# A change to a kernel

A Trainium2 kernel in Tile. Each change is traced through the code before it is run; then its result is given, and at the end why.

## The inputs

From the reference program:

~~~python
D_MODEL = 1024
BATCH = 1
SEQ = 256
DEPTH = 4
N_MIXERS = 3
HEAD_DIM = 64
RMS_EPS = 1e-6
NSA_HEADS = 16
NSA_GROUPS = 4
NSA_REP = NSA_HEADS // NSA_GROUPS
NSA_KV = NSA_GROUPS * HEAD_DIM
CMP_BLOCK = 32
CMP_STRIDE = 16
CMP_HIDDEN = 256
SLC_BLOCK = 64
SLC_TOPK = 16
WINDOW = 512
WIN_QBLOCK = 128
NSA_Q_CHUNK = 64
NSA_IN = NSA_HEADS * HEAD_DIM + 6 * NSA_KV + 3 * NSA_HEADS
NSA_SPLITS = [NSA_HEADS * HEAD_DIM + i * NSA_KV for i in range(7)]
MOBA_HEADS = 16
MOBA_BLOCK = 256
MOBA_TOPK = 3
MOBA_Q_CHUNK = 32
CONV_WIDTH = 3
D_FF = -(-8 * D_MODEL // (3 * 256)) * 256
kernel_name = "hybrid_nsa_moba_shortconv_trunk"
_drawn_inputs = setup_inputs
def setup_inputs(seed: int = 0) -> dict:
    key = jax.random.key(seed)
    ks = jax.random.split(key, 20)
    f32 = jnp.float32
    n_a = (DEPTH + 2) // 3
    n_b = (DEPTH + 1) // 3
    n_c = DEPTH // 3
    def w(k, shape, fan_in):
        return jax.random.normal(k, shape, f32) * (fan_in ** -0.5)
    def gain(k, shape):
        return 1.0 + 0.02 * jax.random.normal(k, shape, f32)
    return {
        "x": jax.random.normal(ks[0], (BATCH, SEQ, D_MODEL), f32),
        "norm_mix": gain(ks[1], (DEPTH, D_MODEL)),
        "norm_ffn": gain(ks[2], (DEPTH, D_MODEL)),
        "norm_final": gain(ks[3], (D_MODEL,)),
        "ffn_w_gate": w(ks[4], (DEPTH, D_MODEL, D_FF), D_MODEL),
        "ffn_w_up": w(ks[5], (DEPTH, D_MODEL, D_FF), D_MODEL),
        "ffn_w_down": w(ks[6], (DEPTH, D_FF, D_MODEL), D_FF),
        "nsa_w_in": w(ks[7], (n_a, D_MODEL, NSA_IN), D_MODEL),
        "nsa_w_out": w(ks[8], (n_a, NSA_HEADS * HEAD_DIM, D_MODEL), NSA_HEADS * HEAD_DIM),
        "nsa_cmp_pos_k": 0.1 * jax.random.normal(ks[9], (n_a, CMP_BLOCK, HEAD_DIM), f32),
        "nsa_cmp_pos_v": 0.1 * jax.random.normal(ks[10], (n_a, CMP_BLOCK, HEAD_DIM), f32),
        "nsa_cmp_k_w1": w(ks[11], (n_a, CMP_BLOCK * HEAD_DIM, CMP_HIDDEN), CMP_BLOCK * HEAD_DIM),
        "nsa_cmp_k_w2": w(ks[12], (n_a, CMP_HIDDEN, HEAD_DIM), CMP_HIDDEN),
        "nsa_cmp_v_w1": w(ks[13], (n_a, CMP_BLOCK * HEAD_DIM, CMP_HIDDEN), CMP_BLOCK * HEAD_DIM),
        "nsa_cmp_v_w2": w(ks[14], (n_a, CMP_HIDDEN, HEAD_DIM), CMP_HIDDEN),
        "moba_w_in": w(ks[15], (n_b, D_MODEL, 3 * MOBA_HEADS * HEAD_DIM), D_MODEL),
        "moba_w_out": w(ks[16], (n_b, MOBA_HEADS * HEAD_DIM, D_MODEL), MOBA_HEADS * HEAD_DIM),
        "conv_w_in": w(ks[17], (n_c, D_MODEL, 3 * D_MODEL), D_MODEL),
        "conv_w": w(ks[18], (n_c, CONV_WIDTH, D_MODEL), CONV_WIDTH),
        "conv_w_out": w(ks[19], (n_c, D_MODEL, D_MODEL), D_MODEL),
    }
def setup_inputs(seed=0):
    import zlib
    import numpy as np
    out = dict(_drawn_inputs(seed))
    spreads = {}
    factors = {'norm_final': 3.001, 'nsa_cmp_pos_k': 6.399}
    for name, (base, spread) in spreads.items():
        noise = np.random.default_rng([zlib.crc32(name.encode()), seed]).standard_normal(out[name].shape)
        drawn = base * np.exp(spread * noise) if base else spread * noise
        out[name] = __import__('jax').numpy.asarray(drawn.astype(out[name].dtype))
    for name, factor in factors.items():
        out[name] = (out[name] * factor).astype(out[name].dtype)
    return out
~~~

## The kernel

This version passes the check below. Parts that the changes do not touch are left out, as marked.

~~~python
from contextlib import ExitStack
import numpy as np
import concourse.bass as bass
import concourse.tile as tile
from concourse import mybir
from concourse.masks import make_identity
F32 = mybir.dt.float32
F32R = mybir.dt.float32r
AF = mybir.ActivationFunctionType
OP = mybir.AluOpType
AX = mybir.AxisListType
PSUM = bass.MemoryType.PSUM
P = 128
D = 1024
S = 256
KT = D // P
NT = S // P
DFF = 2816
FT = DFF // P
DH = 64
EPS = 1e-6
QSCALE = 0.125
NEG = -3.0e38
PART = 8
LAYERS = range(4)
AHEAD = 5
RAW_BUFS = 4
W_BUFS = 5
PR_BUFS = 4
FF_BUFS = 24
ROW_BUFS = 7
PT_BUFS = 5
PS_BUFS = {"A": 4, "B": 3, "C": 1}
NSA_ORDER = ("A K0 q K3 F q F K1 F q F E G K2 q C c0 s D q s T t0 V q s T P q P s T P q T s "
             "c1 s P T t1 s P T s P T P T P").split()
MOBA_ORDER = ("V0 k q k q s k q T s k P q T s k P q T s V1 P T k q s P k T q s P k T q s P T s P O T O O P "
              "O O O O O O O O").split()
OUT_STEPS = [(range(4), range(5)), (range(4), [5]), ([4], range(6)), (range(4), [6]), ([4], [6]), ([5], range(7)),
             (range(4), [7]), ([4], [7]), ([5], [7]), ([6], range(8)), ([7], range(8))]
LO = {"V": "vp", "q": "vp", "nsa_out": "p", "moba_out": "vvvp", "G": "vvp", "K": "vp", "A": "vp", "moba_q": "p", "moba_V": "vp", "moba_k": "vvvp"}
HI = {"q": "aav", "A": "aav", "G": "aav", "K": "av", "nsa_out": "a", "moba_out": "v", "moba_k": "avv", "moba_V": "aav", "moba_q": "avv", "V": "a"}
OUT_BANKS = "AAAB"
CMP_BANK = "B"
GELU = "vector"
CONE = "vector"
NPAIR = 8
NCMP = 15
TANH_C = 0.7978845608028654
class Kernel:
    def __init__(self, ctx, tc, ap):
        self.tc, self.nc, self.ap = tc, tc.nc, ap
        self.const = ctx.enter_context(tc.tile_pool(name="const", bufs=1))
        self.wp = ctx.enter_context(tc.tile_pool(name="wp", bufs=3))
        self.work = ctx.enter_context(tc.tile_pool(name="work", bufs=2))
        self.ps = ctx.enter_context(tc.tile_pool(name="ps", bufs=2, space=PSUM))
        self.pos = 0
# ... lines 57 to 62 left out
    def uid(self, s):
        self.n += 1
        return f"{s}_{self.n}"
    def sb(self, shape, tag, dt=F32, bufs=2):
        return self.work.tile(shape, dt, tag=tag, name=self.uid(tag), bufs=bufs)
    def ff(self, shape, dt=F32R):
        return self.work.tile(shape, dt, tag="ff", name=self.uid("ff"), bufs=FF_BUFS)
    def row(self):
        return self.sb([P, S], "row", bufs=ROW_BUFS)
    def bank(self, tag):
        return self.ps.tile([P, 512], F32, tag=tag, name=self.uid("ps" + tag), bufs=PS_BUFS[tag])
    def load_part(self, q, cut=1):
        t = self.wp.tile([P, PART * P], F32, tag="raw", name=f"raw{q}", bufs=RAW_BUFS)
        n = PART * P // cut
        for i in range(cut):
            self.nc.sync.dma_start(t[:, i * n:(i + 1) * n], self.ap["w"][q, :, i * n:(i + 1) * n])
        self.raw[q] = t
    def split_part(self, q):
        nc = self.nc
        if self.names[q] == "F":
            t = self.wp.tile([P, PART * P], F32, tag="whi", name=f"wf{q}", bufs=W_BUFS)
# ... lines 84 to 86 left out
        if q not in self.raw:
            self.load_part(q)
        src = self.raw.pop(q)
        hi = self.wp.tile([P, PART * P], F32R, tag="whi", name=f"whi{q}", bufs=W_BUFS)
        lo = self.wp.tile([P, PART * P], F32R, tag="wlo", name=f"wlo{q}", bufs=W_BUFS)
        lo_eng, hi_eng = (e.get(self.names[q], d) for e, d in ((LO, "v"), (HI, "a")))
        eng = {"p": nc.gpsimd, "v": nc.vector}[lo_eng[q % len(lo_eng)]]
        copy = {"a": nc.scalar.copy, "v": nc.vector.tensor_copy}[hi_eng[q % len(hi_eng)]]
        n = PART * P // (2 if q < 4 else 1)
        for o in range(0, PART * P, n):
            c = slice(o, o + n)
            copy(hi[:, c], src[:, c])
            eng.tensor_tensor(out=lo[:, c], in0=src[:, c], in1=hi[:, c].bitcast(F32), op=OP.subtract)
        self.parts[q] = (hi, lo)
    def take(self, n=1):
        q, o = divmod(self.pos, PART)
        assert o + n <= PART
        for x in range(q, min(q + AHEAD, self.nblk)):
            if x not in self.parts:
                self.split_part(x)
        self.pos += n
        hi, lo = self.parts[q]
        return hi[:, o * P:(o + n) * P], lo[:, o * P:(o + n) * P]
    def mm3(self, out, wt, act, first, last):
        mm = self.nc.tensor.matmul
        mm(out, wt[0], act[0], start=first, stop=False)
        mm(out, wt[0], act[1], start=False, stop=False)
        mm(out, wt[1], act[0], start=False, stop=last)
    def group_wide(self, outs, acts, ks=range(KT)):
        mm = self.nc.tensor.matmul
        last = (FT if len(acts) == FT else KT) - 1
        todo = [(k, o) for k in ks for o in outs]
        while todo:
            size = min(PART - self.pos % PART, len(todo))
            run = [(k, o, self.take()) for k, o in todo[:size]]
            todo = todo[size:]
            if not todo and self.sums is None:
                self.rms_sums()
            def high(of):
                for k, o, w in of:
                    mm(o, w[0], acts[k].rearrange("p i s -> p (i s)"), start=(k == 0), stop=(k == last))
            high(x for x in run if x[0] < last)
            for k, o, w in run:
                mm(o[:, :S], w[1], acts[k][:, 0, :], start=False, stop=False)
            high(x for x in run if x[0] == last)
    def group(self, outs, acts):
        n = len(acts)
        for k, a in enumerate(acts):
            if k == n - 1 and self.sums is None:
                self.rms_sums()
            for o in outs:
                self.mm3(o, self.take(), (a[:, 0, :], a[:, 1, :]), k == 0, k == n - 1)
    def split(self, dst, src):
        self.nc.scalar.copy(dst[:, 0], src)
        self.nc.vector.tensor_tensor(out=dst[:, 1], in0=src, in1=dst[:, 0].bitcast(F32), op=OP.subtract)
    def prep(self, k, norm):
        nc = self.nc
        h = self.h[k]
        g = self.gain[:, norm, k:k + 1]
        if k == 0:
            self.at = [None] * KT
            self.scaled_rows = []
            self.ssq = None
        if norm < 8:
            a = self.work.tile([P, 2, S], F32R, tag="at", name=self.uid("at"), bufs=8)
# ... lines 152 to 154 left out
        else:
            hg = self.row()
            nc.vector.tensor_scalar(hg, h, g, None, op0=OP.mult)
            self.scaled_rows.append(hg)
        if k == 0:
            self.ssq = self.sb([P, S], "ssq", bufs=1)
            nc.scalar.activation(self.ssq, h, AF.Square)
            return
        sq = self.row()
        nc.scalar.activation(sq, h, AF.Square)
        if k < KT - 1:
            nc.gpsimd.tensor_tensor(out=self.ssq, in0=self.ssq, in1=sq, op=OP.add)
        else:
            self.sq = sq
    def turn_rows(self, k):
        if k == 0:
            self.turned = [[self.bank(c) for _ in range(NT)] for c in "AB"]
        for t in range(NT):
            c = slice(k % 4 * P, (k % 4 + 1) * P)
            self.nc.tensor.transpose(self.turned[k // 4][t][:, c], self.scaled_rows[k][:, t * P:(t + 1) * P],
                                     self.ident)
    def rms_sums(self):
        nc = self.nc
        pt = self.sums = self.bank("C" if self.norm == 8 else "B")
        for t in range(NT):
            c = slice(t * P, (t + 1) * P)
            nc.tensor.matmul(pt[:, t:t + 1], self.ssq[:, c], self.ones, start=True, stop=False)
            nc.tensor.matmul(pt[:, t:t + 1], self.sq[:, c], self.ones, start=False, stop=True)
    def rms_tokens(self):
        nc = self.nc
        v = self.sb([P, NT], "var")
        nc.vector.tensor_scalar(v, self.sums[:, :NT], 1.0 / D, EPS, op0=OP.mult, op1=OP.add)
        self.rstd = self.sb([P, NT], "rstd")
        nc.gpsimd.tensor_tensor(out=self.rstd, in0=v, in1=self.mhalf, op=OP.pow)
    def rms_rows(self):
        nc = self.nc
        pb = self.bank("B")
        for t in range(NT):
            nc.tensor.transpose(pb[:, t * P:(t + 1) * P], self.rstd[:, t:t + 1].to_broadcast([P, P]), self.ident)
        self.rb = self.sb([P, S], "rb", bufs=1)
        nc.vector.tensor_copy(self.rb, pb[:, :S])
    def begin(self, norm):
        self.norm, self.sums, self.rstd, self.rb = norm, None, None, None
        self.late = []
        return self.at
    def project(self, puts, at):
        ps = [self.bank("AABB"[i])[:, :S] for i in range(len(puts))]
        self.group(ps, at)
        self.late += zip(puts, ps)
        if self.rstd is None:
            self.rms_tokens()
            return
        if self.rb is None:
            self.rms_rows()
        for put, p in self.late:
            put(p)
        self.late = []
    def out_step(self, step, acts, norm):
        if step == 0:
            self.outs = {}
        cols, ks = OUT_STEPS[step]
        for m in cols:
            if m not in self.outs:
                self.outs[m] = self.bank("AAAABBAA"[m])
        self.group_wide([self.outs[m] for m in cols], acts, ks)
        if ks[-1] == KT - 1:
            self.put_out([self.outs[m] for m in cols], cols[0], norm)
    def put_out(self, ps, m, norm):
        for i, p in enumerate(ps):
            h = self.h[m + i]
            self.nc.vector.tensor_tensor(out=h, in0=p[:, :S], in1=h, op=OP.add)
            self.nc.vector.tensor_tensor(out=h, in0=p[:, S:], in1=h, op=OP.add)
        for i in range(len(ps)):
            self.prep(m + i, norm)
        if norm == 8:
            for k in range(max(m - 4, 0), m + len(ps) - 4):
                self.turn_rows(k)
    def out_proj(self, acts, norm):
        m = 0
        for n in (4, 1, 1, 1, 1):
            ps = [self.bank(OUT_BANKS[i]) for i in range(n)]
            self.group_wide(ps, acts, range(len(acts)))
            self.put_out(ps, m, norm)
            m += n
    def normed(self, k, norm):
        nc = self.nc
        if k % 2 == 0:
            self.pair = self.sb([P, 2, 2, S], "pt", F32R, bufs=PT_BUFS)
        a, x = self.pair[:, k % 2], self.row()
        nc.vector.scalar_tensor_tensor(x, self.h[k], self.gain[:, norm, k:k + 1], self.rb, op0=OP.mult, op1=OP.mult)
        self.split(a, x)
        return a
    def ffn(self, norm):
        nc = self.nc
        hs, at, final = [], self.begin(norm), []
        def half(dst, p, scale):
            nc.scalar.copy(dst, p[:, S:])
            nc.vector.tensor_tensor(out=dst, in0=p[:, :S], in1=dst, op=OP.add)
            if scale:
                nc.vector.tensor_tensor(out=dst, in0=dst, in1=self.rb, op=OP.mult)
        def act(pg, pu, scale):
            gu = self.sb([P, 2, S], "gu")
            sg, hf = self.row(), self.row()
            half(gu[:, 0, :], pg, scale)
            nc.scalar.activation(sg, gu[:, 0, :], AF.Silu)
            half(gu[:, 1, :], pu, scale)
            nc.vector.tensor_tensor(out=hf, in0=sg, in1=gu[:, 1, :], op=OP.mult)
            h2 = self.ff([P, 2, S])
            self.split(h2, hf)
            hs.append(h2)
        def products(f, a):
            p = [self.bank(c) for c in ("AA", "CB", "AA", "AA", "BB")[f - 2 if f < 4 else 2 + f % 3]]
            for o in p:
                self.group_wide([o], a)
            return p
        ps = [self.bank(c) for c in "AABB"]
        self.group_wide(ps, at)
        self.rms_tokens()
        p = products(2, at)
        self.rms_rows()
        for f in range(2):
# ... lines 276 to 283 left out
        self.out_proj(hs, norm + 1)
    def scaled(self, p):
        f = self.row()
        self.nc.vector.tensor_tensor(out=f, in0=p, in1=self.rb, op=OP.mult)
        return f
    def values(self, at, put):
        ws = [self.take(4) for _ in range(KT)]
        ps = [self.bank("A") for _ in range(NT)]
        mm = self.nc.tensor.matmul
        for k, a in enumerate(at):
            if k == KT - 1 and self.sums is None:
                self.rms_sums()
            for t, p in enumerate(ps):
                s = slice(t * P, (t + 1) * P)
                mm(p, a[:, 0, s], ws[k][0], start=(k == 0), stop=False)
                mm(p, a[:, 0, s], ws[k][1], start=False, stop=False)
                mm(p, a[:, 1, s], ws[k][0], start=False, stop=(k == KT - 1))
        if self.rstd is None:
            self.rms_tokens()
        for t, p in enumerate(ps):
            put(t, p)
    def softmax(self, cols, gates):
        nc = self.nc
        pr = self.sb([P, 3 * S], "pr", bufs=PR_BUFS)
        mn = self.sb([P, 4], "mn", bufs=3)
        den = self.sb([P, 4], "den", bufs=3)
        rc = self.sb([P, 4], "rc", bufs=3)
        for j, (src, c) in enumerate(cols):
            n = c.stop - c.start
            nc.vector.tensor_tensor_reduce(pr[:, c], src, self.mask[:, S - n:], -QSCALE, 3.0e38, OP.add, OP.min,
                                           mn[:, j:j + 1])
        for j, (src, c) in enumerate(cols):
            nc.scalar.activation(pr[:, c], pr[:, c], AF.Exp, bias=mn[:, j:j + 1],
                                 scale=-1.0, accum_out=den[:, j:j + 1])
        nc.vector.reciprocal(rc, den)
        for j, (src, c) in enumerate(cols):
            nc.gpsimd.tensor_scalar(pr[:, c], pr[:, c], rc[:, j:j + 1], gates[j], op0=OP.mult, op1=OP.mult)
        return pr
    def steps(self, order, does):
        n = {}
        for step in order:
            k = step[0]
            n[k] = int(step[1:]) if step[1:] else n.get(k, -1) + 1
            does[k](n[k])
    def put_keys(self, dst, p):
        nc = self.nc
        f = self.scaled(p)
        for i in range(2):
            r = slice(i * DH, (i + 1) * DH)
            nc.scalar.copy(dst[r, 0, i, :], f[r])
            nc.vector.tensor_tensor(out=dst[r, 1, i, :], in0=f[r], in1=dst[r, 0, i, :].bitcast(F32), op=OP.subtract)
    def pad_keys(self):
        for kt in self.keys:
            for a in range(2):
                self.nc.gpsimd.memset(kt[(1 - a) * DH:(2 - a) * DH, :, a, :].bitcast(F32), 0.0)
    def moba(self, norm):
        nc, at = self.nc, self.begin(norm)
        mm = nc.tensor.matmul
        v = [[], []]
        def put_values(t, p):
            r = self.rstd[:, t:t + 1]
            for c in range(2):
                x = self.ff([P, 2, S])
                src = p[:, c * S:(c + 1) * S]
                nc.scalar.activation(x[:, 0, :], src, AF.Identity, scale=r)
                nc.vector.scalar_tensor_tensor(x[:, 1, :], src, r, x[:, 0, :].bitcast(F32), op0=OP.mult,
                                               op1=OP.subtract)
                v[t].append(x)
        qs, outs, prs, pend = [], [], [], []
        def project_k(p):
            self.project([lambda x: self.put_keys(self.keys[p % 4], x)], at)
        def project_q(p):
            q = self.ff([P, 2, S])
            self.project([lambda x: self.split(q, self.scaled(x))], at)
            qs.append(q)
        def scores(p):
            q, kt = qs[p], self.keys[p % 4]
            s = []
            for t in range(NT):
                n = (t + 1) * P
                o = self.bank("A")[:, :2 * n].rearrange("p (a s) -> p a s", a=2)
                c = slice(t * P, (t + 1) * P)
                mm(o, q[:, 0, c], kt[:, 0, :, :n], start=True, stop=False)
                mm(o, q[:, 1, c], kt[:, 0, :, :n], start=False, stop=False)
                mm(o, q[:, 0, c], kt[:, 1, :, :n], start=False, stop=True)
                s.append(o)
            cols = [(s[t][:, i], slice((t + i) * S if t else i * P, (t + i + 1) * S if t else (i + 1) * P))
                    for t in range(NT) for i in range(2)]
            prs.append(self.softmax(cols, [1.0] * 4))
        def turn(p):
            pr = prs[p]
            b0, b1 = self.bank("B"), self.bank("B")
# ... lines 376 to 380 left out
            t0 = self.sb([P, 2, 512], "pt", F32R, bufs=PT_BUFS)
            t1 = self.sb([P, 2, S], "pt", F32R, bufs=PT_BUFS)
            self.split(t0, b0)
            self.split(t1, b1[:, :S])
            pend.append((t0, t1))
        def weigh(p):
            t0, t1 = pend[p]
            o = self.bank("C")
# ... lines 389 to 394 left out
            for i in range(2):
                r = slice(i * DH, (i + 1) * DH)
                src = o[r, i * S:(i + 1) * S]
                nc.scalar.copy(d[r, 0, :], src)
                nc.vector.tensor_tensor(out=d[r, 1, :], in0=src, in1=d[r, 0, :].bitcast(F32), op=OP.subtract)
            outs.append(d)
        self.steps(MOBA_ORDER, {"V": lambda _: self.values(at, put_values), "k": project_k, "q": project_q,
                                "s": scores, "T": turn, "P": weigh, "O": lambda n: self.out_step(n, outs, norm + 1)})
    def nsa(self, j, norm):
        nc, at = self.nc, self.begin(norm)
        mm = nc.tensor.matmul
        w2 = self.sb([P, 2, 2, P], "w2", bufs=1)
        nc.sync.dma_start(w2, self.ap["w2"][j])
        pos = self.sb([P, 2, 16], "pos", bufs=1)
        nc.sync.dma_start(pos, self.ap["cpos"][j])
        xs = [self.sb([P, 656], "pt", bufs=PT_BUFS) for _ in range(2)]
        for a in range(2):
            nc.gpsimd.memset(xs[a][:, 512:], 0.0)
            x = xs[a][:, 512:640].rearrange("p (r c) -> p r c", c=16)
            for i in range(2):
                nc.vector.tensor_copy(x[:, :, i], pos[:, a, 8 * i:8 * i + 8])
        def put_raw(a, gp):
            def put(p):
                f = self.scaled(p)
                for i in range(2):
                    src = f[i * DH:(i + 1) * DH].rearrange("p (c r i) -> p i r c", i=2, r=8)
                    o = (2 * gp + i) * P
                    dst = xs[a][:, o:o + P].rearrange("p (r c) -> p r c", c=16)
                    nc.vector.tensor_copy(dst[:DH], src[:, 0])
                    nc.scalar.copy(dst[DH:], src[:, 1])
            return put
        def project_raw(_):
            self.project([put_raw(a, gp) for a in range(2) for gp in range(2)], at)
        def put_keys(b, gp):
            def put(p):
                f = self.scaled(p)
                for i in range(2):
                    kk = self.keys[2 * gp + i]
                    r, o = slice(i * DH, (i + 1) * DH), slice((1 - i) * DH, (2 - i) * DH)
                    nc.scalar.copy(kk[r, 0, b, :], f[r])
                    nc.scalar.copy(kk[o, 0, b, :], f[r])
                    for eng, d in ((nc.vector, r), (nc.gpsimd, o)):
                        eng.tensor_tensor(out=kk[d, 1, b, :], in0=f[r], in1=kk[r, 0, b, :].bitcast(F32),
                                          op=OP.subtract)
            return put
        gates = self.sb([P, NT, 48], "gates", bufs=1)
        def put_gates(p):
            f = self.scaled(p)
            pg = self.bank("B")
            for t in range(NT):
                nc.tensor.transpose(pg[:, t * P:(t + 1) * P], f[:, t * P:(t + 1) * P], self.ident)
            nc.scalar.activation(gates, pg[:, :S].rearrange("p (t c) -> p t c", t=NT)[:, :, 80:], AF.Exp, scale=-1.0)
            nc.vector.tensor_scalar(gates, gates, 1.0, None, op0=OP.add)
            nc.vector.reciprocal(gates, gates)
        qs = []
        def project_q(_):
            q = self.ff([P, 2, S])
            def put(p):
                f = self.scaled(p)
                for i in range(2):
                    r, o = slice(i * DH, (i + 1) * DH), slice((1 - i) * DH, (2 - i) * DH)
                    nc.scalar.copy(q[r, i, :], f[r])
                    nc.vector.tensor_tensor(out=q[o, i, :], in0=f[r], in1=q[r, i, :].bitcast(F32), op=OP.subtract)
            self.project([put], at)
            qs.append(q)
        hidden, vc, zk = [], [], self.zk
        pc = []
        def compress(n):
            if n == 0:
                pc.append(self.bank("B")[:, :320].rearrange("p (n c) -> p n c", n=4))
            for jj in range(4 * n, 4 * n + 4):
                w = self.take(4)[0]
                for i in range(4):
                    a, hf = divmod(i, 2)
                    x = xs[a]
                    src = bass.AP(tensor=x.tensor, offset=x.offset + jj % 8 * 16 + jj // 8,
                                  ap=[list(x.ap[0]), [P, 5], [1, 16]])
                    mm(pc[0][:, 2 * hf + a], w[:, i * P:(i + 1) * P], src, start=(jj == 0 and i == 0),
                       stop=(jj == 15), skip_group_check=True)
# ... lines 474 to 488 left out
        def compress_keys(_):
            gt = hidden[0]
            pk = self.bank("B")
            for i in range(2):
                mm(pk[:, :DH], w2[:, 0, i, :], gt[:, i, :DH], start=(i == 0), stop=(i == 1))
            src = pk[:, :DH].rearrange("p (g c) -> p g c", g=4)
            nc.scalar.copy(zk[:, :, 112:128], src)
            nc.vector.tensor_tensor(out=zk[:, :, 240:256], in0=src, in1=zk[:, :, 112:128].bitcast(F32), op=OP.subtract)
        def compress_values(_):
# ... lines 498 to 512 left out
            for g in range(4):
                x, o = vc[g], g * P
                for r in range(4):
                    rows = slice(r * 32, (r + 1) * 32)
                    nc.scalar.copy(x[rows, r, :DH], pv[rows, o:o + DH])
                    nc.vector.tensor_tensor(out=x[rows, r, DH:], in0=pv[rows, o + DH:o + P],
                                            in1=x[rows, r, :DH].bitcast(F32), op=OP.subtract)
        ptc = self.sb([P, 4, S], "ptc", F32R, bufs=1)
        phs = []
        def compressed(gp):
            p = self.bank(CMP_BANK)
            for i in range(8):
                q = qs[4 * gp + i // 2][:, i % 2, :]
                for n, c in enumerate((112, 240)):
                    mm(p[:, :S], zk[:, 2 * gp + i // 4, c - 16 * i:c - 16 * i + P], q, start=(i == 0 and n == 0),
                       stop=(i == 7 and n == 1))
            sc = self.row()
            nc.scalar.copy(sc, p[:, :S])
            pq = self.bank(CMP_BANK)
            for t in range(NT):
                nc.tensor.transpose(pq[:, t * P:(t + 1) * P], sc[:, t * P:(t + 1) * P], self.ident)
            pc = self.row()
            p3 = pc.rearrange("p (h c) -> p h c", c=16)
            nc.vector.tensor_tensor(out=pc, in0=pq[:, :S], in1=self.cneg, op=OP.add)
            mx = self.sb([P, 16], "cmx")
            bc = mx[:, :, None].to_broadcast([P, 16, 16])
            nc.vector.tensor_reduce(out=mx, in_=p3, op=OP.max, axis=AX.X)
            nc.vector.tensor_tensor(out=p3, in0=p3, in1=bc, op=OP.subtract)
            nc.scalar.activation(pc, pc, AF.Exp, scale=QSCALE)
            getattr(nc, CONE).tensor_tensor(out=pc, in0=pc, in1=self.cone, op=OP.mult)
            nc.vector.tensor_reduce(out=mx, in_=p3, op=OP.add, axis=AX.X)
            nc.vector.tensor_scalar(mx, mx, 1e-30, None, op0=OP.max)
            nc.vector.reciprocal(mx, mx)
            m2 = mx.rearrange("p (t h) -> p t h", t=NT)
            nc.vector.tensor_tensor(out=m2, in0=m2, in1=gates[:, :, 8 * gp:8 * gp + 8], op=OP.mult)
            nc.vector.tensor_tensor(out=p3, in0=p3, in1=bc, op=OP.mult)
            ph = self.sb([P, 16, 2, 16], "ph", F32R, bufs=1)
            nc.scalar.copy(ph[:, :, 0, :], p3)
            nc.vector.tensor_tensor(out=ph[:, :, 1, :], in0=p3, in1=ph[:, :, 0, :].bitcast(F32), op=OP.subtract)
            phs.append(ph)
        def turn_compressed(gp):
            ph = phs[gp]
            pf = ph.bitcast(F32).rearrange("p (t g r) i c -> p t g (r i c)", t=NT, g=2)
            pt = self.bank(CMP_BANK)
            for g in range(2):
                for t in range(NT):
                    nc.tensor.transpose(pt[:, g * S + t * P:g * S + (t + 1) * P], pf[:, t, g, :], self.ident)
            nc.scalar.copy(ptc[:, 2 * gp:2 * gp + 2, :], pt.rearrange("p (g s) -> p g s", g=2))
        v = [[], []]
        def put_values(t, p):
            r = self.rstd[:, t:t + 1]
            for b in range(2):
                v[t].append([])
                for gp in range(2):
                    x = self.ff([P, 2, 3, DH])
                    o = b * S + gp * P
                    src = p[:, o:o + P].rearrange("p (g d) -> p g d", g=2)
                    nc.scalar.activation(x[:, :, 0::2, :], src[:, :, None, :].to_broadcast([P, 2, 2, DH]),
                                         AF.Identity, scale=r)
                    nc.vector.scalar_tensor_tensor(x[:, :, 1, :], src, r, x[:, :, 0, :].bitcast(F32), op0=OP.mult,
                                                   op1=OP.subtract)
                    v[t][b].append(x.rearrange("p g i d -> p g (i d)"))
        def scores(p):
            kk = self.keys[p // 2]
            s0 = self.bank("A").rearrange("p (i b s) -> p i b s", i=2, b=2)
            s1 = [self.bank("A").rearrange("p (b s) -> p b s", b=2) for _ in range(2)]
            for i in range(2):
                for n in range(2):
                    mm(s0[:, i], qs[p][:, i, :P], kk[:, n, :, :P], start=(n == 0), stop=(n == 1))
            for i in range(2):
                for n in range(2):
                    mm(s1[i], qs[p][:, i, P:], kk[:, n], start=(n == 0), stop=(n == 1))
            prs.append([])
            for i in range(2):
                cols = [(s0[:, i, b], slice(b * P, (b + 1) * P)) for b in range(2)]
                cols += [(s1[i][:, b], slice((1 + b) * S, (2 + b) * S)) for b in range(2)]
                h = 2 * p + i
                g = [gates[:, t, 16 * (b + 1) + h:16 * (b + 1) + h + 1] for t in range(2) for b in range(2)]
                prs[p].append(self.softmax(cols, g))
        prs, pend, outs = [], [], []
        def turn(p):
            b0, b1 = [self.bank("B") for _ in range(2)], self.bank("B")
            for i, pr in enumerate(prs[p]):
# ... lines 596 to 602 left out
                x = self.sb([P, 2, 512], "pt", F32R, bufs=PT_BUFS)
                self.split(x, b0[b])
                t0.append(x)
            t1 = self.sb([P, 2, 512], "pt", F32R, bufs=PT_BUFS)
            self.split(t1, b1)
            pend.append((t0, t1))
        def weigh(p):
            g, (t0, t1) = p // 2, pend[p]
            o = self.bank("C")
# ... lines 612 to 628 left out
            d = self.ff([P, 2, S])
            self.split(d, f)
            outs.append(d)
        def project_keys(i):
            self.project([put_keys(i // 2, i % 2)], at)
        self.steps(NSA_ORDER, {
            "A": project_raw, "K": project_keys, "G": lambda _: self.project([put_gates], at),
            "F": compress, "E": activate, "C": compress_keys, "D": compress_values, "q": project_q,
            "c": compressed, "s": scores,
            "V": lambda _: self.values(at, put_values), "t": turn_compressed, "T": turn, "P": weigh})
        self.out_proj(outs, norm + 1)
    def conv(self, norm):
        nc, at = self.nc, self.begin(norm)
        outs = []
        def puts(c):
            cg, y = self.row(), self.row()
            zt = self.sb([P, 2 * S], "gu")
            nc.gpsimd.memset(zt[:, :2], 0.0)
            z = zt[:, 2:S + 2]
            def put_c(x):
                nc.vector.tensor_tensor(out=cg, in0=x, in1=self.rb, op=OP.mult)
                nc.gpsimd.tensor_tensor(out=cg, in0=cg, in1=self.rb, op=OP.mult)
            def put_u(x):
                nc.vector.tensor_tensor(out=z, in0=x, in1=cg, op=OP.mult)
                cw = self.cw
                nc.vector.tensor_scalar(y, z, cw[:, c, 2:3], None, op0=OP.mult)
                nc.vector.scalar_tensor_tensor(y, zt[:, 1:S + 1], cw[:, c, 1:2], y, op0=OP.mult, op1=OP.add)
                nc.vector.scalar_tensor_tensor(y, zt[:, 0:S], cw[:, c, 0:1], y, op0=OP.mult, op1=OP.add)
                nc.gpsimd.tensor_tensor(out=y, in0=y, in1=self.rb, op=OP.mult)
            def put_b(x):
                f = self.row()
                nc.vector.tensor_tensor(out=f, in0=x, in1=y, op=OP.mult)
                d = self.ff([P, 2, S])
                self.split(d, f)
                outs.append(d)
            return put_c, put_u, put_b
        for c in range(KT):
            if c == 0:
                self.project(puts(c), at)
            else:
                for put in puts(c):
                    self.project([put], at)
        self.out_proj(outs, norm + 1)
    def run(self):
        nc, const, ap = self.nc, self.const, self.ap
        self.gain = const.tile([P, 9, KT], F32, tag="gain", name="gain")
        nc.scalar.dma_start(self.gain, ap["gain"])
        self.h = []
        x = const.tile([P, KT, S], F32, tag="h", name="h")
# ... lines 678 to 680 left out
        for k in range(0, KT, 2):
            nc.sync.dma_start(x[:, k:k + 2, :], ap["xt"][:, k:k + 2, :])
            q = k // 4
            if k % 4 == 0:
                self.raw[q] = self.wp.tile([P, PART * P], F32, tag="raw", name=f"raw{q}", bufs=RAW_BUFS)
# ... lines 686 to 689 left out
        def load(name, shape):
            t = const.tile(shape, F32, tag=name, name=name)
            nc.sync.dma_start(t, ap[name])
            return t
        self.mask = load("mask", [P, S])
        self.cneg = load("cneg", [P, S])
        self.cone = load("cone", [P, S])
        self.cw = load("cw", [P, KT, 3])
        self.ident = const.tile([P, P], F32, tag="ident", name="ident")
        make_identity(nc, self.ident)
        self.ones = const.tile([P, 1], F32, tag="ones", name="ones")
        nc.vector.memset(self.ones, 1.0)
        warm = const.tile([P, 1], F32, tag="warm", name="warm")
        nc.scalar.activation(warm, self.ones, AF.Exp)
        self.mhalf = const.tile([P, NT], F32, tag="mhalf", name="mhalf")
        nc.vector.memset(self.mhalf, -0.5)
        self.keys = [const.tile([P, 2, 2, S], F32R, tag=f"keys{i}", name=f"keys{i}") for i in range(4)]
        self.zk = const.tile([P, 4, 368], F32R, tag="zk", name="zk")
# ... lines 708 to 736 left out
def wide_tiles(w, cols):
    k, n = w.shape[0] // P, len(cols) // P
    return w[:, cols].reshape(k, P, n, P).transpose(0, 2, 1, 3).reshape(k * n, P, P)
def stream():
    r = lambda a, n: np.arange(a, a + n)
    s = []
    def add(step, name, j, cols, rows=r(0, D)):
        s.append((step, name, j, rows, cols))
    def out(name, j, step, n=D):
        for cols in [r(0, 512)] + [r(m * P, P) for m in range(4, KT)]:
            add(step, name, j, cols, r(0, n))
    def pieces(m, name, j, step):
        cols, ks = (np.concatenate([r(x * P, P) for x in of]) for of in OUT_STEPS[m])
        add(step, name, j, cols, ks)
    for i in LAYERS:
        j = i // 3
        n = {}
        if i % 3 == 0:
            for step in NSA_ORDER:
                k = step[0]
                n[k] = m = int(step[1:]) if step[1:] else n.get(k, -1) + 1
                cols = {"A": r(1024, 512), "K": r(1536 + m // 2 * 512 + m % 2 * P, P), "G": r(2480, P),
                        "V": np.concatenate([r(1792, 256), r(2304, 256)]), "q": r(m * P, P)}.get(k)
                if k == "F":
                    add(k, "nsa_cmp_w1", j, r(0, 512), r(m * 512, 512))
                elif cols is not None:
                    add(k, "nsa_w_in", j, cols)
            out("nsa_w_out", j, "nsa_out")
        elif i % 3 == 1:
            for step in MOBA_ORDER:
                k = step[0]
                n[k] = m = int(step[1:]) if step[1:] else n.get(k, -1) + 1
                cols = {"V": r(2048 + m * 512, 512), "k": r(1024 + m * P, P), "q": r(m * P, P)}.get(k)
                if k == "O":
                    pieces(m, "moba_w_out", j, "moba_out")
                elif cols is not None:
                    add("moba_" + k, "moba_w_in", j, cols)
        else:
# ... lines 775 to 784 left out
    return s
def tiles(x):
    x = dict(x)
    x["ffn_gate_up"] = np.concatenate([x["ffn_w_gate"], x["ffn_w_up"]], axis=2)
    x["nsa_cmp_w1"] = np.concatenate([x["nsa_cmp_k_w1"], x["nsa_cmp_v_w1"]], axis=2)
    ts = []
    for _, name, j, rows, cols in stream():
        ts.append(wide_tiles(x[name][j][rows], cols))
    t = np.concatenate(ts)
    assert t.shape[0] % PART == 0
    return np.ascontiguousarray(t.reshape(-1, PART, P, P).transpose(0, 2, 1, 3)).reshape(-1, P, PART * P)
# ... lines 796 to 817 left out
def kernel(**inputs):
# ... lines 819 to 822 left out
    for name, a in layout({k: np.asarray(v) for k, v in inputs.items()}).items():
        a = np.ascontiguousarray(a)
        arrays[f"in_{name}"] = a
        ap[name] = nc.dram_tensor(f"in_{name}", a.shape, mybir.dt.from_np(a.dtype), kind="ExternalInput").ap()
    ap["out"] = nc.dram_tensor("out", (S, D), F32, kind="ExternalOutput").ap()
# ... lines 828 to 832 left out
~~~

## The check

Each version is built for the chip and then run in the instruction-level simulator with its race detector on. The run must end, and the outputs must be finite and agree with the reference within bounds. A version can fail by a data race, a semaphore race, a deadlock, NaN or inf, wrong values, a read of memory that it has not written, or a refusal by the build. The simulator fills memory that was never written with NaN and refuses most reads of bytes that still belong to an earlier tile. Tile gives a tile its slot at its first write; tiles of one tag take their slots in the order in which the code first writes them, while other ready work may be reordered; a deadlock over slots is found when the kernel is built. The race detector takes semaphore waits and drains, with what follows from them, as order. Queue order serves between TensorE's matmuls and transposes, except in the row-tile case below; on another engine it does not order a compute instruction's write after an earlier compute instruction's read, whatever the distance. It also counts as data races, when nothing orders them, two engines on one PSUM bank and 32-partition quadrant, reads included; two matmuls from different row tiles of one tiling mode into one bank and quadrant; and two Pool instructions in which different Q7 cores both read or both write the same 16 partitions, the cores being counted from each operand's start partition. A wait on an engine's compute instruction covers its earlier compute instructions. Most reads of SBUF or PSUM bytes last written under another tensor's name are refused, padding included.

## Change 1, to the kernel above

~~~diff
--- before.py
+++ after.py
@@ -30,16 +30,17 @@
 FF_BUFS = 24
 ROW_BUFS = 7
 PT_BUFS = 5
-PS_BUFS = {"A": 4, "B": 3, "C": 1}
-NSA_ORDER = ("A K0 q K3 F q F K1 F q F E G K2 q C c0 s D q s T t0 V q s T P q P s T P q T s "
-             "c1 s P T t1 s P T s P T P T P").split()
-MOBA_ORDER = ("V0 k q k q s k q T s k P q T s k P q T s V1 P T k q s P k T q s P k T q s P T s P O T O O P "
-              "O O O O O O O O").split()
-OUT_STEPS = [(range(4), range(5)), (range(4), [5]), ([4], range(6)), (range(4), [6]), ([4], [6]), ([5], range(7)),
-             (range(4), [7]), ([4], [7]), ([5], [7]), ([6], range(8)), ([7], range(8))]
+PS_BUFS = {"A": 3, "B": 3, "C": 2}
+NSA_ORDER = ("A G K0 q F K2 g q F s F F E V C T c D x s q K1 t s P T q P s T c q x K3 t P T s q P s c T x q s t P T "
+             "q P s c T x O t P T O O P O O O O O O O O O").split()
+MOBA_ORDER = ("V0 k q k q s k q s T k P q s T k P q s T V1 P k q s T k P q s T k P q s T s P O T T O P O P "
+              "O O O O O O O O O").split()
+OUT_STEPS = [(range(3), range(5)), (range(3), [5]), ([3], range(6)), (range(3), [6]), ([3], [6]), ([4], range(7)),
+             (range(3), [7]), ([3], [7]), ([4], [7]), ([5], range(8)), ([6], range(8)), ([7], range(8))]
+OUT_STEP_BANKS = "AAACBCBA"
 LO = {"V": "vp", "q": "vp", "nsa_out": "p", "moba_out": "vvvp", "G": "vvp", "K": "vp", "A": "vp", "moba_q": "p", "moba_V": "vp", "moba_k": "vvvp"}
 HI = {"q": "aav", "A": "aav", "G": "aav", "K": "av", "nsa_out": "a", "moba_out": "v", "moba_k": "avv", "moba_V": "aav", "moba_q": "avv", "V": "a"}
-OUT_BANKS = "AAAB"
+OUT_BANKS = "AAABCCBA"
 CMP_BANK = "B"
 GELU = "vector"
 CONE = "vector"
@@ -90,8 +91,8 @@
         hi = self.wp.tile([P, PART * P], F32R, tag="whi", name=f"whi{q}", bufs=W_BUFS)
         lo = self.wp.tile([P, PART * P], F32R, tag="wlo", name=f"wlo{q}", bufs=W_BUFS)
         lo_eng, hi_eng = (e.get(self.names[q], d) for e, d in ((LO, "v"), (HI, "a")))
-        eng = {"p": nc.gpsimd, "v": nc.vector}[lo_eng[q % len(lo_eng)]]
-        copy = {"a": nc.scalar.copy, "v": nc.vector.tensor_copy}[hi_eng[q % len(hi_eng)]]
+        eng = {"p": nc.gpsimd, "v": nc.vector}[lo_eng[q % len(lo_eng)] if q >= 4 else "v"]
+        copy = {"a": nc.scalar.copy, "v": nc.vector.tensor_copy}[hi_eng[q % len(hi_eng)] if q >= 4 else "a"]
         n = PART * P // (2 if q < 4 else 1)
         for o in range(0, PART * P, n):
             c = slice(o, o + n)
@@ -136,6 +137,15 @@
                 self.rms_sums()
             for o in outs:
                 self.mm3(o, self.take(), (a[:, 0, :], a[:, 1, :]), k == 0, k == n - 1)
+    def group_low_last(self, outs, acts):
+        mm = self.nc.tensor.matmul
+        tiles = [(a, i, self.take()) for a in acts for i in range(len(outs))]
+        for n, (a, i, w) in enumerate(tiles):
+            for part in range(2):
+                mm(outs[i], w[0], a[:, part, :], start=(n < len(outs) and part == 0), stop=False)
+        self.rms_sums()
+        for n, (a, i, w) in enumerate(tiles):
+            mm(outs[i], w[1], a[:, 0, :], start=False, stop=(n >= len(tiles) - len(outs)))
     def split(self, dst, src):
         self.nc.scalar.copy(dst[:, 0], src)
         self.nc.vector.tensor_tensor(out=dst[:, 1], in0=src, in1=dst[:, 0].bitcast(F32), op=OP.subtract)
@@ -163,7 +173,7 @@
         sq = self.row()
         nc.scalar.activation(sq, h, AF.Square)
         if k < KT - 1:
-            nc.gpsimd.tensor_tensor(out=self.ssq, in0=self.ssq, in1=sq, op=OP.add)
+            (nc.gpsimd if norm else nc.vector).tensor_tensor(out=self.ssq, in0=self.ssq, in1=sq, op=OP.add)
         else:
             self.sq = sq
     def turn_rows(self, k):
@@ -186,6 +196,10 @@
         nc.vector.tensor_scalar(v, self.sums[:, :NT], 1.0 / D, EPS, op0=OP.mult, op1=OP.add)
         self.rstd = self.sb([P, NT], "rstd")
         nc.gpsimd.tensor_tensor(out=self.rstd, in0=v, in1=self.mhalf, op=OP.pow)
+        if self.norm in (0, 2, 6):
+            self.nrstd, self.qrstd = self.sb([P, NT], "nrstd"), self.sb([P, NT], "qrstd")
+            for dst, by in ((self.nrstd, -1.0), (self.qrstd, QSCALE)):
+                nc.gpsimd.tensor_scalar(dst, self.rstd, by, None, op0=OP.mult)
     def rms_rows(self):
         nc = self.nc
         pb = self.bank("B")
@@ -198,8 +212,8 @@
         self.late = []
         return self.at
     def project(self, puts, at):
-        ps = [self.bank("AABB"[i])[:, :S] for i in range(len(puts))]
-        self.group(ps, at)
+        ps = [self.bank("AABB"[i] if len(puts) > 1 else self.single)[:, :S] for i in range(len(puts))]
+        (self.group if self.pos else self.group_low_last)(ps, at)
         self.late += zip(puts, ps)
         if self.rstd is None:
             self.rms_tokens()
@@ -215,7 +229,7 @@
         cols, ks = OUT_STEPS[step]
         for m in cols:
             if m not in self.outs:
-                self.outs[m] = self.bank("AAAABBAA"[m])
+                self.outs[m] = self.bank(OUT_STEP_BANKS[m])
         self.group_wide([self.outs[m] for m in cols], acts, ks)
         if ks[-1] == KT - 1:
             self.put_out([self.outs[m] for m in cols], cols[0], norm)
@@ -232,7 +246,7 @@
     def out_proj(self, acts, norm):
         m = 0
         for n in (4, 1, 1, 1, 1):
-            ps = [self.bank(OUT_BANKS[i]) for i in range(n)]
+            ps = [self.bank(OUT_BANKS[m + i]) for i in range(n)]
             self.group_wide(ps, acts, range(len(acts)))
             self.put_out(ps, m, norm)
             m += n
@@ -263,7 +277,7 @@
             self.split(h2, hf)
             hs.append(h2)
         def products(f, a):
-            p = [self.bank(c) for c in ("AA", "CB", "AA", "AA", "BB")[f - 2 if f < 4 else 2 + f % 3]]
+            p = [self.bank(c) for c in (("AC", "CB")[f - 2] if f < 4 else ("BB", "AA", "CC")[f % 3])]
             for o in p:
                 self.group_wide([o], a)
             return p
@@ -312,9 +326,11 @@
             n = c.stop - c.start
             nc.vector.tensor_tensor_reduce(pr[:, c], src, self.mask[:, S - n:], -QSCALE, 3.0e38, OP.add, OP.min,
                                            mn[:, j:j + 1])
+        m2 = mn.rearrange("p (t i) -> p t i", t=NT)
+        nc.vector.tensor_tensor(out=m2, in0=m2, in1=self.rstd[:, :, None].to_broadcast([P, NT, 2]), op=OP.mult)
         for j, (src, c) in enumerate(cols):
             nc.scalar.activation(pr[:, c], pr[:, c], AF.Exp, bias=mn[:, j:j + 1],
-                                 scale=-1.0, accum_out=den[:, j:j + 1])
+                                 scale=self.nrstd[:, j // 2:j // 2 + 1], accum_out=den[:, j:j + 1])
         nc.vector.reciprocal(rc, den)
         for j, (src, c) in enumerate(cols):
             nc.gpsimd.tensor_scalar(pr[:, c], pr[:, c], rc[:, j:j + 1], gates[j], op0=OP.mult, op1=OP.mult)
@@ -338,6 +354,7 @@
                 self.nc.gpsimd.memset(kt[(1 - a) * DH:(2 - a) * DH, :, a, :].bitcast(F32), 0.0)
     def moba(self, norm):
         nc, at = self.nc, self.begin(norm)
+        self.single = "C"
         mm = nc.tensor.matmul
         v = [[], []]
         def put_values(t, p):
@@ -354,7 +371,7 @@
             self.project([lambda x: self.put_keys(self.keys[p % 4], x)], at)
         def project_q(p):
             q = self.ff([P, 2, S])
-            self.project([lambda x: self.split(q, self.scaled(x))], at)
+            self.project([lambda x: self.split(q, x)], at)
             qs.append(q)
         def scores(p):
             q, kt = qs[p], self.keys[p % 4]
@@ -402,6 +419,7 @@
                                 "s": scores, "T": turn, "P": weigh, "O": lambda n: self.out_step(n, outs, norm + 1)})
     def nsa(self, j, norm):
         nc, at = self.nc, self.begin(norm)
+        self.single = "C"
         mm = nc.tensor.matmul
         w2 = self.sb([P, 2, 2, P], "w2", bufs=1)
         nc.sync.dma_start(w2, self.ap["w2"][j])
@@ -438,11 +456,13 @@
                                           op=OP.subtract)
             return put
         gates = self.sb([P, NT, 48], "gates", bufs=1)
+        rows = []
         def put_gates(p):
-            f = self.scaled(p)
+            rows.append(self.scaled(p))
+        def turn_gates(_):
             pg = self.bank("B")
             for t in range(NT):
-                nc.tensor.transpose(pg[:, t * P:(t + 1) * P], f[:, t * P:(t + 1) * P], self.ident)
+                nc.tensor.transpose(pg[:, t * P:(t + 1) * P], rows[0][:, t * P:(t + 1) * P], self.ident)
             nc.scalar.activation(gates, pg[:, :S].rearrange("p (t c) -> p t c", t=NT)[:, :, 80:], AF.Exp, scale=-1.0)
             nc.vector.tensor_scalar(gates, gates, 1.0, None, op0=OP.add)
             nc.vector.reciprocal(gates, gates)
@@ -450,11 +470,10 @@
         def project_q(_):
             q = self.ff([P, 2, S])
             def put(p):
-                f = self.scaled(p)
                 for i in range(2):
                     r, o = slice(i * DH, (i + 1) * DH), slice((1 - i) * DH, (2 - i) * DH)
-                    nc.scalar.copy(q[r, i, :], f[r])
-                    nc.vector.tensor_tensor(out=q[o, i, :], in0=f[r], in1=q[r, i, :].bitcast(F32), op=OP.subtract)
+                    nc.scalar.copy(q[r, i, :], p[r])
+                    nc.vector.tensor_tensor(out=q[o, i, :], in0=p[r], in1=q[r, i, :].bitcast(F32), op=OP.subtract)
             self.project([put], at)
             qs.append(q)
         hidden, vc, zk = [], [], self.zk
@@ -518,46 +537,49 @@
                     nc.vector.tensor_tensor(out=x[rows, r, DH:], in0=pv[rows, o + DH:o + P],
                                             in1=x[rows, r, :DH].bitcast(F32), op=OP.subtract)
         ptc = self.sb([P, 4, S], "ptc", F32R, bufs=1)
-        phs = []
-        def compressed(gp):
+        phs, scs = [], []
+        def compressed(g):
             p = self.bank(CMP_BANK)
-            for i in range(8):
-                q = qs[4 * gp + i // 2][:, i % 2, :]
+            for i in range(4):
+                q = qs[2 * g + i // 2][:, i % 2, :]
                 for n, c in enumerate((112, 240)):
-                    mm(p[:, :S], zk[:, 2 * gp + i // 4, c - 16 * i:c - 16 * i + P], q, start=(i == 0 and n == 0),
-                       stop=(i == 7 and n == 1))
+                    mm(p[:, :S], zk[:, g, c - 16 * i:c - 16 * i + P], q, start=(i == 0 and n == 0),
+                       stop=(i == 3 and n == 1))
             sc = self.row()
             nc.scalar.copy(sc, p[:, :S])
-            pq = self.bank(CMP_BANK)
+            scs.append(sc)
+        def soften_compressed(g):
+            pq, sc = self.bank(CMP_BANK), scs[g]
             for t in range(NT):
                 nc.tensor.transpose(pq[:, t * P:(t + 1) * P], sc[:, t * P:(t + 1) * P], self.ident)
-            pc = self.row()
-            p3 = pc.rearrange("p (h c) -> p h c", c=16)
-            nc.vector.tensor_tensor(out=pc, in0=pq[:, :S], in1=self.cneg, op=OP.add)
-            mx = self.sb([P, 16], "cmx")
-            bc = mx[:, :, None].to_broadcast([P, 16, 16])
+            half = lambda x: x[:, :S].rearrange("p (t c) -> p t c", t=NT)[:, :, :DH]
+            row = self.row()
+            pc = row[:, :P].rearrange("p (t c) -> p t c", t=NT)
+            p3 = row[:, :P].rearrange("p (h c) -> p h c", c=16)
+            nc.vector.tensor_tensor(out=pc, in0=half(pq), in1=half(self.cneg), op=OP.add)
+            mx = self.sb([P, 8], "cmx")
+            bc = mx[:, :, None].to_broadcast([P, 8, 16])
             nc.vector.tensor_reduce(out=mx, in_=p3, op=OP.max, axis=AX.X)
             nc.vector.tensor_tensor(out=p3, in0=p3, in1=bc, op=OP.subtract)
-            nc.scalar.activation(pc, pc, AF.Exp, scale=QSCALE)
-            getattr(nc, CONE).tensor_tensor(out=pc, in0=pc, in1=self.cone, op=OP.mult)
+            for t in range(NT):
+                nc.scalar.activation(pc[:, t], pc[:, t], AF.Exp, scale=self.qrstd[:, t:t + 1])
+            getattr(nc, CONE).tensor_tensor(out=pc, in0=pc, in1=half(self.cone), op=OP.mult)
             nc.vector.tensor_reduce(out=mx, in_=p3, op=OP.add, axis=AX.X)
             nc.vector.tensor_scalar(mx, mx, 1e-30, None, op0=OP.max)
             nc.vector.reciprocal(mx, mx)
             m2 = mx.rearrange("p (t h) -> p t h", t=NT)
-            nc.vector.tensor_tensor(out=m2, in0=m2, in1=gates[:, :, 8 * gp:8 * gp + 8], op=OP.mult)
+            nc.vector.tensor_tensor(out=m2, in0=m2, in1=gates[:, :, 4 * g:4 * g + 4], op=OP.mult)
             nc.vector.tensor_tensor(out=p3, in0=p3, in1=bc, op=OP.mult)
-            ph = self.sb([P, 16, 2, 16], "ph", F32R, bufs=1)
+            ph = self.sb([P, 8, 2, 16], "ph", F32R)
             nc.scalar.copy(ph[:, :, 0, :], p3)
             nc.vector.tensor_tensor(out=ph[:, :, 1, :], in0=p3, in1=ph[:, :, 0, :].bitcast(F32), op=OP.subtract)
             phs.append(ph)
-        def turn_compressed(gp):
-            ph = phs[gp]
-            pf = ph.bitcast(F32).rearrange("p (t g r) i c -> p t g (r i c)", t=NT, g=2)
+        def turn_compressed(g):
+            pf = phs[g].bitcast(F32).rearrange("p (t r) i c -> p t (r i c)", t=NT)
             pt = self.bank(CMP_BANK)
-            for g in range(2):
-                for t in range(NT):
-                    nc.tensor.transpose(pt[:, g * S + t * P:g * S + (t + 1) * P], pf[:, t, g, :], self.ident)
-            nc.scalar.copy(ptc[:, 2 * gp:2 * gp + 2, :], pt.rearrange("p (g s) -> p g s", g=2))
+            for t in range(NT):
+                nc.tensor.transpose(pt[:, t * P:(t + 1) * P], pf[:, t, :], self.ident)
+            nc.scalar.copy(ptc[:, g, :], pt[:, :S])
         v = [[], []]
         def put_values(t, p):
             r = self.rstd[:, t:t + 1]
@@ -635,10 +657,12 @@
             "A": project_raw, "K": project_keys, "G": lambda _: self.project([put_gates], at),
             "F": compress, "E": activate, "C": compress_keys, "D": compress_values, "q": project_q,
             "c": compressed, "s": scores,
-            "V": lambda _: self.values(at, put_values), "t": turn_compressed, "T": turn, "P": weigh})
-        self.out_proj(outs, norm + 1)
+            "g": turn_gates, "x": soften_compressed,
+            "V": lambda _: self.values(at, put_values), "t": turn_compressed, "T": turn, "P": weigh,
+            "O": lambda n: self.out_step(n, outs, norm + 1)})
     def conv(self, norm):
         nc, at = self.nc, self.begin(norm)
+        self.single = "A"
         outs = []
         def puts(c):
             cg, y = self.row(), self.row()
@@ -757,11 +781,12 @@
                 n[k] = m = int(step[1:]) if step[1:] else n.get(k, -1) + 1
                 cols = {"A": r(1024, 512), "K": r(1536 + m // 2 * 512 + m % 2 * P, P), "G": r(2480, P),
                         "V": np.concatenate([r(1792, 256), r(2304, 256)]), "q": r(m * P, P)}.get(k)
-                if k == "F":
+                if k == "O":
+                    pieces(m, "nsa_w_out", j, "nsa_out")
+                elif k == "F":
                     add(k, "nsa_cmp_w1", j, r(0, 512), r(m * 512, 512))
                 elif cols is not None:
                     add(k, "nsa_w_in", j, cols)
-            out("nsa_w_out", j, "nsa_out")
         elif i % 3 == 1:
             for step in MOBA_ORDER:
                 k = step[0]
~~~

### Trace

1. The diff, in order.
 - Constants: PSUM tags A 4→3, B 3, C 1→2; new `NSA_ORDER`, `MOBA_ORDER`, `OUT_STEPS` (12 entries), `OUT_STEP_BANKS`, `OUT_BANKS`.
 - `split_part`: parts 0..3 go to ScalarE and VectorE.
 - `group_low_last`: new, used by `project` while `self.pos` is 0.
 - `prep`: the `ssq` add moves to VectorE at norm 0.
 - `rms_tokens`: new [P, 2] tiles `nrstd`, `qrstd`.
 - `project`: a single put uses bank `self.single`. `out_step`, `out_proj` and `products` get new banks.
 - `softmax`: rstd enters through `mn` and the Exp scale; q stays raw in both attentions.
 - Gates are split into G and g; compressed attention goes per group g (c, x, t), with `ph` now [P, 8, 2, 16] on two slots.
 - NSA output goes through `out_step`; `stream` follows.

2. PSUM total: 3 + 3 + 2 = 8 banks, the whole memory.

3. `group_low_last` on A: 8 acts × 4 outs = 32 tiles, parts 0..3. Start falls at n = 0..3, part 0, one per bank; stop at n = 28..31. The take order is k outer, column inner, as `wide_tiles` lays it out. Do the early takes deadlock? The take of part 3 splits up to part 7 with five `whi`/`wlo` slots. Part 5 waits for part 0, whose `hi` readers need only parts 0..3 and the acts, and whose `lo` readers additionally follow `rms_sums`. Neither needs part 5. Waiting splits do not stop other ready work, so slots come free.

4. Start of NSA: A holds A,A,B,B and sums takes the third B. `rms_tokens` reads sums, and G takes C. `rms_rows` needs a B, freed by that read. The late puts then run. No cycle. Conv: A,A,B plus sums; its next single is the third A, then pb; also closed.

5. NSA order expanded: q0 F0 K2 g q1 F1 s0 F2 F3 E V C T0 c0 D x0 s1 q2 K1 t0 s2 P0 T1 q3 P1 s3 T2 c1 q4 x1 K3 t1 P2 T3 s4 q5 P3 s5 c2 T4 x2 q6 s6 t2 P4 T5 q7 P5 s7 c3 T6 x3 O0 t3 P6 T7 O1 O2 P7 O3..O11. Keys: s0 needs K0, K2; s4 needs K1, K3; both precede. Group c_g needs q up to 2g+1: c1 follows q3, c3 follows q7. Each t_g precedes P_2g. Gates are written at g before s0. There are 12 O steps: 1 + 2 + 9.

6. Do O steps read missing outputs? O0 uses outs 0..4 and P5 has run; O1 uses 5; O2 uses 0..5; O3 uses 6 after P7. MoBA: O0 after P5, O2 after P6, O3 after P7, again 12. There k4 rewrites `keys[0]` after s0 and k7 `keys[3]` after s3, and V1 precedes P4.

7. Banks held by O: m0..m2 take all three A from O0 to O6. The last s is before O0, T and t use B, P prints C. m3 takes C at O2, leaving one C for P7. m7's A comes after O6. The left-out lines of `weigh` may ask for other banks; that cannot be settled here.

8. Slots. `pr`: two per NSA s; live pairs peak at s1+s2, s4+s5 and similar, four of four. `pt`: T takes three and the next T always follows the previous P; T0 with the two `xs` makes five. MoBA T6+T7 makes four. `ff`: values 8, vc 4, outs up to 8 and a few q, about 20 of 24, hidden aside. `row`: the gate row and one `sc` at a time fit in seven.

9. Stream counts: O tiles 15+3+6+3+1+7+3+1+1+8+8+8 = 64, a multiple of 8, so takes of 4 stay aligned. k runs from 0 (start) to 7 (stop) in each column, and `pieces` concatenates the same ranges. `put_out` fires when `ks[-1]` is 7, in columns 0-2, 3, 4, 5, 6, 7, so `prep` goes in order. How `names` maps parts is left out; MoBA already has such uneven pieces.

10. Softmax algebra. Score partitions are query tokens of tile t, and j//2 = t in both column lists. pr = −QSCALE·(s + mask), mn its minimum. exp(−rstd·pr + rstd·mn) equals the old value with q scaled by rstd. Even a 3e38 mask scaled by 0.125 times rstd drives Exp to 0. `nrstd` is made for norms 0, 2, 6, exactly the attention layers, before any s. `mn` as (t i) is [P, 2, 2], all four columns written.

11. Compressed group: i = 0..3 places the slices 112−16i and 240−16i on rows 16i..16i+15; i = 3, n = 0 covers 64..191 and misses 240. Rows 64..127 get zeros and are not used after `half`. `row[:, :P]` as two halves of 64 matches eight head blocks, t outer. Gates 4g..4g+3 give [P, 2, 4]. `ph` regrouped as (r i c) = 128 and transposed per t fills `ptc[:, g]`. Using the first half of each `cneg`/`cone` tile relies on heads being alike; `layout` is left out.

12. q put read from PSUM: `nc.scalar.copy(q[r, i, :], p[r])` then VectorE with `in0=p[r]` and `in1=q[r, i, :]`. Is it a bank conflict? For one i VectorE reads the copy's result, so it comes after. ScalarE for i = 1 is on partitions 64..127 and VectorE for i = 0 on 0..63, different quadrants, which the Trainium skill's PSUM page says may be accessed together. There is one PSUM input, so the two-PSUM-input rule is met, and one SBUF input, so no quadrant hang pair.

13. Pool additions: two `tensor_scalar` on SBUF, starting at partition 0; the Q7 cores match their own partitions. Tile supplies waits for rstd.

14. FFN: ps A,A,B,B; products(2) takes A and C, products(3) C and B; later CC, BB, AA rotate within 3/3/2. The final turned rows: A,A plus m7's A is three; B,B is written at k = 4; sums C follows m4/m5. The ffn loop and the tail of `run` are partly unseen.

15. SBUF: `nrstd`/`qrstd` add 4 × 8 B (4 × 32 B if padded); `cmx` gives back 2 × 32 B; `ph` is 1 × 2048 B against 2 × 1024 B. Printed tags come to roughly 207 KiB, close to the ≈208 KiB usable. The full byte total needs left-out allocations, but net growth is at most about 64 B.

16. Weighing: no certain fault was met. The riskiest access is the direct PSUM read of q by two engines, closed by the dependence through `q[r, i, :]`. The next is the A banks held over O0..O6, closed by s7 preceding O0. Residual risk lies in the unseen `weigh`, `layout` and SBUF margin. A pass is expected.

Verdict before the run: it passes the check (chance of passing: 84 in 100).

### Result

The version passed the check. It also gave the right result on a Trainium2 chip.

## Why change 1 passed

A near version read memory that it had not written, or went out of bounds:

~~~text
RuntimeError: Attempt to read data for sbuf tensor gates_21_167 (id: 45) accessed memory that's uninitialized
~~~

From that version to this one:

~~~diff
--- before.py
+++ after.py
@@ -32,5 +32,5 @@
 PT_BUFS = 5
 PS_BUFS = {"A": 3, "B": 3, "C": 2}
-NSA_ORDER = ("A K0 q F K2 q F s G F F E g V C T c D x s q K1 t s P T q P s T c q x K3 t P T s q P s c T x q s t P T "
+NSA_ORDER = ("A G K0 q F K2 g q F s F F E V C T c D x s q K1 t s P T q P s T c q x K3 t P T s q P s c T x q s t P T "
              "q P s c T x O t P T O O P O O O O O O O O O").split()
 MOBA_ORDER = ("V0 k q k q s k q s T k P q s T k P q s T V1 P k q s T k P q s T k P q s T s P O T T O P O P "
~~~

The place most easily broken is the gate tile. In NSA `scores`, `gates[:, t, 16 * (b + 1) + h:...]` goes to `softmax`, where `nc.gpsimd.tensor_scalar(pr[:, c], pr[:, c], rc[:, j:j + 1], gates[j], ...)` reads it. Only `turn_gates`, the step `g`, writes that tile. This change splits gate making into `G` (project the row) and `g` (transpose, Exp, add one, reciprocal), so the order string alone decides whether a writer precedes the reader.

The passing string begins `A G K0 q F K2 g q F s`: `G` fills `rows[0]`, `g` writes `gates`, then the first `s` reads it. Tile orders a read after a write that the code has already issued; it does not fetch a later write forward.

The near version has `A K0 q F K2 q F s G F F E g`. Its first `s` comes before both `G` and `g`, so the first read of `gates` has no earlier writer. The message says just this: `gates_21_167` "accessed memory that's uninitialized". It names the tensor but not the instruction; the reader is likely that first softmax, since the other reader, in `soften_compressed`, comes after `g` in both strings. The rule comes from the code and the message: a tile read by a compute instruction such as this `tensor_scalar` must be written, in code order, before that read.

The trace in hindsight. Step 5 decided it: the expansion puts `g` ahead of s0 and says "Gates are written at g before s0", which is precisely what the near version lacks. The closing step ranks the direct PSUM read and the A banks as riskiest and leaves the gate order out, though step 5 had closed it. The recounts hold: 64 tiles over 12 output steps, parts 0..3, and printed tags of 212384 B, about 207 KiB. Steps 7, 8, 9, 11, 14 and 15 leaned on left-out lines (`weigh`, `compress_values`, `names`, `layout`, `ffn`, `run`). The pass settles those doubts for this version: banks and space suffice, and the halved `cneg` and `cone` give right values.

To carry over. When a change splits a producer into two steps of a hand-written order string, expand the string and check that the step which finally writes the tile comes before the first step that reads it.
